# A change to a kernel

A Trainium2 kernel in raw Bass. Each change is traced through the code before it is run; then its result is given, and at the end why.

## The inputs

From the reference program:

~~~python
D_MODEL = 2048
BATCH = 1
SEQ = 512
DEPTH = 1
DEC_BATCH = 8
DEC_SEQ = 1
PAST_LEN = 1024
PAGE_SIZE = 128
N_HEADS = 16
HEAD_DIM = 64
ATTN_WIDTH = N_HEADS * HEAD_DIM
IDX_HEADS = 16
IDX_DIM = 64
TOPK_MAX = 256
POOL_WINDOWS = (2, 4, 8, 16)
POOL_GROUPS = 4
POOL_WIDTH = D_MODEL // 2
POOL_GROUP_WIDTH = POOL_WIDTH // POOL_GROUPS
POOL_STATE_LEN = 15
D_FF = 4 * D_MODEL
Q_BLOCK = 128
EPS = 1e-6
IN_WIDTHS = (ATTN_WIDTH, ATTN_WIDTH, ATTN_WIDTH, IDX_HEADS * IDX_DIM, IDX_DIM, IDX_HEADS, POOL_WIDTH, D_MODEL, D_MODEL)
N_IN = 3 * ATTN_WIDTH + IDX_HEADS * IDX_DIM + IDX_DIM + IDX_HEADS + POOL_WIDTH + 2 * D_MODEL
kernel_name = 'dsa_pool_gated_hybrid'
_drawn_inputs = setup_inputs
def setup_inputs(seed: int = 0) -> dict:
    key = jax.random.key(seed)
    ks = jax.random.split(key, 20)
    f32 = jnp.float32
    n_pages = PAST_LEN // PAGE_SIZE
    n_used = DEC_BATCH * n_pages
    n_pool = n_used + max(1, n_used // 4)
    def nrm(k, shape, scale):
        return jax.random.normal(k, shape, f32) * scale
    page_table = jax.random.permutation(ks[6], n_pool)[:n_used].reshape(DEC_BATCH, n_pages).astype(jnp.int32)
    return {
        'x_prompt': nrm(ks[0], (BATCH, SEQ, D_MODEL), 1.0),
        'x_sample': nrm(ks[1], (DEC_BATCH, DEC_SEQ, D_MODEL), 1.0),
        'cache_k': nrm(ks[2], (DEPTH, n_pool, PAGE_SIZE, N_HEADS, HEAD_DIM), 1.0),
        'cache_v': nrm(ks[3], (DEPTH, n_pool, PAGE_SIZE, N_HEADS, HEAD_DIM), 1.0),
        'cache_kidx': nrm(ks[4], (DEPTH, n_pool, PAGE_SIZE, IDX_DIM), 1.0),
        'state_pool': nrm(ks[5], (DEPTH, DEC_BATCH, POOL_STATE_LEN, POOL_WIDTH), 1.0),
        'page_table': page_table,
        'norm_mix_g': 1.0 + nrm(ks[7], (DEPTH, D_MODEL), 0.1),
        'w_in': nrm(ks[8], (DEPTH, D_MODEL, N_IN), D_MODEL ** -0.5),
        'b_gate': nrm(ks[9], (DEPTH, 2, D_MODEL), 0.1),
        'w_attn_out': nrm(ks[10], (DEPTH, ATTN_WIDTH, D_MODEL), ATTN_WIDTH ** -0.5),
        'w_pool_group': nrm(ks[11], (DEPTH, POOL_GROUPS, POOL_GROUP_WIDTH, POOL_GROUP_WIDTH), POOL_GROUP_WIDTH ** -0.5),
        'pool_scale': 1.0 + nrm(ks[12], (DEPTH, POOL_WIDTH), 0.1),
        'w_pool_out': nrm(ks[13], (DEPTH, POOL_WIDTH, D_MODEL), POOL_WIDTH ** -0.5),
        'w_out': nrm(ks[14], (DEPTH, D_MODEL, D_MODEL), D_MODEL ** -0.5),
        'norm_ffn_g': 1.0 + nrm(ks[15], (DEPTH, D_MODEL), 0.1),
        'w_up': nrm(ks[16], (DEPTH, D_MODEL, D_FF), D_MODEL ** -0.5),
        'w_down': nrm(ks[17], (DEPTH, D_FF, D_MODEL), D_FF ** -0.5),
        'norm_final_g': 1.0 + nrm(ks[18], (D_MODEL,), 0.1),
    }
def setup_inputs(seed=0):
    import zlib
    import numpy as np
    out = dict(_drawn_inputs(seed))
    spreads = {}
    factors = {'b_gate': 2.983}
    for name, (base, spread) in spreads.items():
        noise = np.random.default_rng([zlib.crc32(name.encode()), seed]).standard_normal(out[name].shape)
        drawn = base * np.exp(spread * noise) if base else spread * noise
        out[name] = __import__('jax').numpy.asarray(drawn.astype(out[name].dtype))
    for name, factor in factors.items():
        out[name] = (out[name] * factor).astype(out[name].dtype)
    return out
~~~

## The kernel

This version passes the check below. Parts that the changes do not touch are left out, as marked.

~~~python
from contextlib import ExitStack
import concourse.bass as bass
from concourse import mybir
F32 = mybir.dt.float32
F32R = mybir.dt.float32r
I32 = mybir.dt.int32
U32 = mybir.dt.uint32
ALU = mybir.AluOpType
ACT = mybir.ActivationFunctionType
AX = mybir.AxisListType
P = 128
D = 2048
SEQ = 512
# ... lines 14 to 19 left out
HD = 64
AW = NH * HD
NJ = AW // P
PW = 1024
NSTATE = 15
FF = 4 * D
EPS = 1e-6
KD = D // P
HC = SEQ // 2 + NB // 2
HP = SEQ // 2
# ... lines 30 to 39 left out
N_U = 1
N_QI = N_U + PW // 256
N_GA = N_QI + AW // 256
GA_PAIRS = 4
N_QKV = N_GA + GA_PAIRS
# ... lines 45 to 58 left out
def program(nc, x_prompt, x_sample, cache_k, cache_v, cache_kidx, state_pool, page_table, norm_mix_g, w_in,
# ... lines 60 to 63 left out
    def sem(name):
        return ctx.enter_context(nc.semaphore(name))
    base = (nc.sbuf_base + 31) // 32 * 32
    R1 = 65536
    R2 = R1 + 66560
    R2C = R2 + 33280
    SM = R2 + 66560
    def at(name, shape, dt, off):
        return nc.alloc_sbuf_tensor_at(name, shape, dt, offset=base + off)
# ... lines 73 to 89 left out
    xt = at("xt", [P, 4, D], F32, R2)
    xs = at("xs", [4, 2, D], F32, R2 + 32768)
    mgh = at("mgh", [P, KD, 2, HC], F32R, R2)
    mgl = at("mgl", [P, KD, 2, HC], F32R, R2 + 33280)
    z2h = at("z2h", [P, KD, 2, HC], F32R, R2)
# ... lines 95 to 101 stand in the diff
    BOFF = [0, 128, 384, 768]
    blk_bias = [bias[:, BOFF[i]:BOFF[i] + P * (i + 1)] for i in range(4)]
    ub = at("ub", [P, 3, 528], F32, R2C + 5120)
    wpg = at("wpg", [P, 4, 2, 256], F32, R2C + 11456)
    st = at("st", [NB * NSTATE, PW], F32, R2C + 19648)
    selw = at("selw", [NB * NSTATE, 4, NB], F32, R2C + 23744)
    corr = at("corr", [P, 4, 16], F32, R2C + 23872)
    kiT = at("kiT", [P, SEQ], F32, R2C + 24128)
    wiT = at("wiT", [P, SEQ], F32, R2C + 26176)
    kg = at("kg", [P, 2, 512], F32, R2C + 28224)
    rl = at("rl", [P, 2, SEQ], F32, R2C + 5120)
    kT2 = at("kT2", [P, 2, 512], F32, R2C + 9216)
    rS = at("rS", [P, 512], F32, R2C + 13312)
    w128 = at("w128", [P, NB, NH], F32, R2C + 15360)
    SC = at("SC", [P, 2, NB, 4], F32, R2C + 15872)
# ... lines 117 to 123 stand in the diff
    pr = at("pr", [P, 2, SEQ], F32, R2C + 19456)
    pT = at("pT", [P, 2, SEQ], F32, R2C + 23552)
    on = at("on", [P, 4, P], F32, R2C + 27648)
    kn = at("kn", [P, 4, P], F32, R2C + 29696)
    kv = at("kv", [P, 4, AW], F32, R2C)
    qb = at("qb", [P, 2, AW], F32, R2C + 16384)
    prod = at("prod", [P, AW], F32, R2C + 24576)
    vN = at("vN", [NB, AW], F32, R2C + 28672)
    ident = at("ident", [P, P], F32, SM)
    ones = at("ones", [P, P], F32, SM + 512)
    vecT = at("vecT", [P, 72], F32, SM + 1024)
    gst = at("gst", [P, 2, 2, HC], F32, SM + 1312)
    scS = at("scS", [NB, PAST + 1], F32, SM + 5472)
    gab = at("gab", [P, 2, 2, 2, HC], F32, SM + 1312)
    gax = at("gax", [P, 2, 2, HC], F32, SM + 9632)
    ga = (gab[:, 0], gax)
    gb = gab[:, 1]
    ssum = at("ssum", [P, 2, HC], F32, SM + 9632)
    rvar = at("rvar", [P, 2, HC], F32, SM + 11712)
    Sall = at("Sall", [P, 2, P], F32, SM + 5472)
    pS = at("pS", [P, 257], F32, SM + 6496)
    hmask = at("hmask", [P, NH], F32, SM + 7552)
    bmask = at("bmask", [P, NB], F32, SM + 7616)
# ... lines 147 to 153 stand in the diff
        n = 4
        for s in shape[1:]:
            n *= s
# ... lines 157 to 161 left out
    qS = small("qS", [P, NJ, NB])
    kS = small("kS", [P, NJ, NB])
    vS = small("vS", [P, NJ, NB])
    ws = small("ws", [P, NJ, NB])
    utail = small("utail", [P, NJ, NSTATE])
    qiB = small("qiB", [P, 2, NJ, NB])
# ... lines 168 to 171 left out
    kiNs = small("kiNs", [NB, HD])
# ... lines 173 to 191 left out
    off, top = top, SM + 14170
# ... lines 193 to 199 left out
    idxf = at("idxf", [NB, TOPK_S], F32, R2C + 32256)
    rowf = at("rowf", [NB, TOPK_S], F32, SM + 8576)
    posf = at("posf", [NB, 2, TOPK_S], F32, R2C + 5120)
# ... lines 203 to 208 stand in the diff
    win = w_in[0].rearrange("(k p) n -> p k n", p=P)
    wao = w_attn_out[0].rearrange("(k p) n -> p k n", p=P)
    wpo = w_pool_out[0].rearrange("(k p) n -> p k n", p=P)
# ... lines 212 to 226 left out
    pe_halves = sem("pe_halves")
    drained = [sem("drained0"), sem("drained1")]
# ... lines 229 to 246 left out
    s_kid = sem("indexer_keys_copied_over")
    s_wi = sem("indexer_weights_written")
    s_nt = sem("natural_transposed")
    s_nd = sem("natural_drained")
# ... lines 251 to 258 stand in the diff
    s_kgt = sem("page_keys_transposed")
    s_kgd = sem("page_keys_drained")
    s_isc = sem("indexer_products")
# ... lines 262 to 269 left out
    s_row = sem("rows_computed")
# ... lines 271 to 273 left out
    s_gout = [sem("gates_stored0"), sem("gates_stored1")]
# ... lines 275 to 277 left out
    s_sc = sem("scores_ready")
# ... lines 279 to 339 left out
    class Order:
# ... lines 341 to 345 left out
        def wait(self):
            self.eng.wait_ge(self.s, self.n if self.it is None else self.it * self.per + self.n)
# ... lines 348 to 356 left out
    def wide(u_half):
# ... lines 358 to 365 left out
    STEPS = [(jj, i, hh) for jj in range(2) for i in range(4) for hh in range(2)]
    def qkv_timeline():
        ev = []
        for n, name in enumerate(["q0", "q1", "k0", "k1", "v0", "v1", "g0", "g1"]):
            for s in range(16):
                ev.append((16 * n + s, "unit", (n, s)))
            ev.append((16 * n + 16.5, "drain", (n, name)))
        for x in range(TOP_PER):
            ev.append((16.6 + 16 * (x // 3) + 0.1 * (x % 3), "top", x))
        for jj in range(2):
# ... lines 376 to 399 left out
    def _(sp):
        sp.dma_start(xs[:, :, :], xsm).then_inc(s_x[4], 16)
        sp.dma_start(xt[:, 0, :], xpr[:, 0, :]).then_inc(s_x[0], 16)
        for r, v in ((0, norm_mix_g), (16, norm_ffn_g)):
            sp.dma_start(vec[r:r + 16, :], v[0].rearrange("(k p) -> k p", p=P)).then_inc(s_vec, 16)
        sp.dma_start(vec[32:64, :], b_gate[0].rearrange("g (k p) -> (g k) p", p=P)).then_inc(s_vec, 16)
        sp.dma_start(vec[64:72, :], pool_scale[0].rearrange("(k p) -> k p", p=P)).then_inc(s_vec, 16)
        for t in range(1, 4):
            sp.dma_start(xt[:, t, :], xpr[:, t, :]).then_inc(s_x[t], 16)
        def slot_free(n):
            sp.wait_ge(lo_done, n * 2 - 2)
        def load(n, par, dst, src):
            sp.dma_start(dst, src).then_inc(raw_in[par], 16)
# ... lines 413 to 418 left out
        sp.dma_start(tabI[:, :], page_table).then_inc(s_tab, 16)
        with nc.allow_non_contiguous_dma(reason="64 table entries"):
            for g in range(NPG):
                sp.dma_start(tabG[16 * g:16 * g + 16, :],
                             page_table[:, g:g + 1].rearrange("b g -> g b").to_broadcast([16, NB])).then_inc(s_tabg, 16)
        sp.dma_start(st[:, :], st_in.rearrange("b r c -> (b r) c")).then_inc(s_st, 16)
        sp.wait_ge(s_xT, KD)
        sp.dma_start(wpg[:, :, :, :], w_pool_group[0].rearrange("g (k p) n -> p g k n", p=P)).then_inc(s_wpg, 16)
        sp.dma_start(pool_sample[0, :, 0:NSTATE - 1, :], st_in[:, 1:NSTATE, :]).then_inc(s_sto, 16)
        for m in range(1, 4):
            slot_free(N_U + m)
            load(N_U + m, (N_U + m) % 2, wide_dst((N_U + m) % 2), win[:, :, OFF_U + 256 * m:OFF_U + 256 * m + 256])
        with sp.Fori(0, 2) as it:
            for k in range(2):
                n = it * 2 + (N_QI + k)
                slot_free(n)
                par = (N_QI + k) % 2
                load(n, par, wide_dst(par), win[:, :, bass.ds(it * 512 + (OFF_QI + 256 * k), 256)])
        with sp.Fori(0, GA_PAIRS // 2) as it:
            for k in range(2):
                n = it * 2 + (N_GA + k)
                slot_free(n)
                par = (N_GA + k) % 2
                load(n, par, wide_dst(par), win[:, :, bass.ds(it * 512 + (OFF_G + 256 * (GATES_A + k)), 256)])
        with sp.Fori(0, QKV_IT) as it:
            for k, o in enumerate((OFF_Q, OFF_K, OFF_V, OFF_G + 256 * GATES_Q)):
                n = it * 4 + (N_QKV + k)
                slot_free(n)
                par = (N_QKV + k) % 2
                load(n, par, wide_dst(par), win[:, :, bass.ds(it * 256 + o, 256)])
# ... lines 449 to 454 stand in the diff
            for k in range(2):
                n = it * 2 + (N_C + k)
                slot_free(n)
                par = (N_C + k) % 2
                for f, w in enumerate((wao, wpo)):
                    sp.dma_start(tall_dst(par)[:, :, 256 * f:256 * f + 256],
                                 w[:, :, bass.ds(it * 512 + 256 * k, 256)]).then_inc(raw_in[par], 16)
        with sp.Fori(0, D_PAIRS // 2) as it:
# ... lines 463 to 467 left out
        with sp.Fori(0, E_GROUPS) as it:
# ... lines 469 to 478 left out
        sp.wait_ge(pe_halves, 2 * (2 * N_E + (E_GROUPS - 1) * 2 * E_PAIRS + 2 * UP_PAIRS))
        sp.dma_start(gfin[:, :], norm_final_g.rearrange("(o d) -> o d", o=1).to_broadcast([P, D])).then_inc(s_gf, 16)
        for t in range(5):
            sp.wait_ge(s_yn, t + 1)
            if t < 4:
                sp.dma_start(y_prompt[0, P * t:P * t + P, :], yrow[:, t % 2, :]).then_inc(s_yo[t % 2], 16)
            else:
                sp.dma_start(y_sample[:, 0, :], yrow[0:NB, 0, :]).then_inc(s_yo[0], 16)
        sp.wait_ge(s_yo[0], 48)
        sp.wait_ge(s_yo[1], 32)
        sp.wait_ge(s_sto, 16)
# ... lines 490 to 496 left out
    def _(act):
        def split_high(u, kind="wide", it=None, per=0):
            n = u // 2
            due = landed(n)
            if it is None:
                act.wait_ge(raw_in[n % 2], due)
                if u > 2:
                    act.wait_ge(pe_halves, 2 * (u - 1))
            else:
                act.wait_ge(raw_in[n % 2], it * (landed(n + per // 2) - due) + due)
                act.wait_ge(pe_halves, it * (2 * per) + 2 * (u - 1))
            act.activation(part(hi, kind, u), raw_unit(kind, u), ACT.Copy).then_inc(hi_done, 1)
# ... lines 509 to 515 left out
        for n, (row, q, rows_, arrived) in enumerate(X_ROWS):
            if arrived is not None:
# ... lines 518 to 528 left out
        for a, b, src in PIECES:
            ins = act.activation(part(hi, "wide", 1)[:, :, a:b], rx[:, :, src], ACT.Copy)
        ins.then_inc(hi_done, 2)
        act.wait_ge(s_vecd, 1)
        for m in range(KD):
            act.wait_ge(s_xT, m + 1)
# ... lines 535 to 565 stand in the diff
                act.wait_ge(s_ssc, b - 1)
            act.activation(kT2[:, b % 2, :], AB[:, 2, :], ACT.Copy).then_inc(s_kgd, 1)
        def gate(u, slot, stored, bias_ap, dst, it=None, per=0):
            if it is None:
                act.wait_ge(pe_halves, 2 * (u + 1))
            else:
                act.wait_ge(pe_halves, it * (2 * per) + 2 * (u + 1))
            act.wait_ge(s_gout[slot], stored + 16)
            hold()
            act.activation(gst[:, slot, :, :], PP[:, u % 2, :, 0:HC], ACT.Sigmoid, bias=bias_ap)\
                .then_inc(drained[u % 2], 1)
            if it is None:
                act.wait_ge(drained[u % 2], u // 2 + 1)
            else:
                act.wait_ge(drained[u % 2], it * (per // 2) + (u // 2 + 1))
            act.dma_start(dst, rows(gst[:, slot, :, :])).then_inc(s_gout[slot], 16)
        with act.Fori(0, GA_PAIRS // 2) as it:
            for k in range(4):
                split_high(2 * N_GA + k + 1, "wide", it, 4)
                gate(2 * N_GA + k, k % 2, it * 32 + 16 * (k // 2), vecT[:, bass.ds(it * 4 + (32 + k), 1)],
                     g_dram[it * 4 + k], it, 4)
        with act.Fori(0, QKV_IT) as it:
# ... lines 588 to 593 stand in the diff
                         vecT[:, bass.ds(it * 2 + (32 + 2 * GATES_Q + s), 1)],
                         g_dram[it * 2 + (2 * GATES_Q + s)], it, 8)
                elif kind == "turn":
                    jj, i, hh = STEPS[x]
# ... lines 598 to 600 left out
                elif kind == "knat":
                    act.wait_ge(s_a3d, it * A3_PER + (A3_AT[(kind, x)] + 2))
                    act.dma_start(kout[:, :, bass.ds(it * 256 + P * x, P)], kn[:, :, :]).then_inc(s_ko, 16)
                elif kind == "vnat":
                    act.wait_ge(s_a3d, it * A3_PER + (A3_AT[(kind, x)] + 2))
                    act.dma_start(vout[:, :, bass.ds(it * 256 + P * x, P)], vn[:, x, :, :]).then_inc(s_vo, 16)
        for m in range(2 * GB_PAIRS):
            u = 2 * N_GB + m
            split_high(u + 1, "wide" if m < 2 * GB_PAIRS - 1 else "tall")
            gate(u, m % 2, 16 * (GA_PAIRS + QKV_IT + m // 2), vecT[:, 32 + 2 * GATES_B + m:33 + 2 * GATES_B + m],
                 g_dram[2 * GATES_B + m])
            if m == 8:
                act.wait_ge(s_smx, 1)
                act.activation(pS[:, :], pS[:, :], ACT.Exp, scale=HD ** -0.5, bias=nm[:, 0:1],
                               accum_out=rs[:, 0:1]).then_inc(s_sex, 1)
        act.wait_ge(pe_halves, 4 * N_C)
# ... lines 617 to 622 stand in the diff
            act.dma_start(ga[par].rearrange("p m f c -> p m (f c)"),
                          g_dram[bass.ds(c * 2, 2)].rearrange("m p c -> p m c")).then_inc(s_ga[par], 16)
        def load_gates_b(c):
            act.dma_start(gb.rearrange("p m f c -> p m (f c)"),
                          g_dram[bass.ds(c * 2 + KD, 2)].rearrange("m p c -> p m c")).then_inc(s_gb, 16)
        act.wait_ge(s_gout[0], 16 * (KD + 1))
        act.wait_ge(s_gout[1], 16 * (KD + 1))
# ... lines 630 to 632 left out
        def split_next(k, it):
            if isinstance(it, int):
                u = 4 * it + k + 1
                split_high(2 * N_C + u, "tall" if u < 2 * C_PAIRS else "wide")
            else:
                split_high(2 * N_C + k + 1, "tall", it, 4)
        def merge(it, kk, more):
# ... lines 640 to 642 left out
            for e in range(2):
                act.wait_ge(s_m, it * 4 + (2 * kk + e + 1))
                hold()
                act.activation(mgh[:, it * 4 + (2 * kk + e), :, :], ga[kk][:, e, :, :], ACT.Copy).then_inc(s_mh, 1)
# ... lines 647 to 667 left out
        def residual(k, it, last, end=False):
# ... lines 669 to 674 left out
            act.activation(h[:, it * 4 + k, :, :], AB[:, 0:2, 0:HC], ACT.Copy).then_inc(s_xrd, 1)
            if not last:
                residual_in(it * 4 + (k + 2), k % 2)
            if end:
                act.wait_ge(pe_halves, 4 * N_E)
                for m in range(2):
                    ffn_high(m)
            act.wait_ge(drained[k % 2], it * 2 + (DR_D + k // 2 + 1))
            hold()
            act.activation(sq[:, k % 2, :, :], h[:, it * 4 + k, :, :], ACT.Square).then_inc(s_hsq, 1)
        act.wait_ge(pe_halves, 4 * N_D)
# ... lines 686 to 695 left out
        def group(it, last):
            for c in range(2 * E_PAIRS):
# ... lines 698 to 704 left out
                if c < 2 * UP_PAIRS:
                    act.wait_ge(pe_halves, it * (4 * E_PAIRS) + 2 * (2 * N_E + c + 1))
                    act.activation(gab[:, 0, c % 2, :, :], PP[:, c % 2, :, 0:HC], ACT.Relu)\
                        .then_inc(drained[c % 2], 1)
                    act.wait_ge(s_rq, it * NJ + (c + 1))
                    act.activation(fh[:, c, :, :], gab[:, 1, c % 2, :, :], ACT.Copy).then_inc(s_fh, 1)
# ... lines 711 to 726 left out
    def _(pool):
        def split_low(u, kind="wide", it=None, per=0):
            pool.wait_ge(hi_done, u + 1 if it is None else it * per + (u + 1))
            pool.tensor_tensor(part(lo, kind, u), raw_unit(kind, u), part(hi, kind, u).bitcast(F32), ALU.subtract)\
                .then_inc(lo_done, 1)
# ... lines 732 to 743 left out
        for g in range(4):
            v = selw[:, g, :]
            pool.affine_select(out=v, in_=v, compare_op=ALU.is_ge, fill=0.0, base=(2 << g) - 16,
                               pattern=[[-NSTATE, NB]], channel_multiplier=1).then_inc(p_ord, 1)
            n += 1
            pool.wait_ge(p_ord, n)
            ins = pool.affine_select(out=v, in_=v, compare_op=ALU.is_ge, fill=0.0, base=NSTATE - 1,
                                     pattern=[[NSTATE, NB]], channel_multiplier=-1)
# ... lines 752 to 754 left out
        for a, b, src in PIECES:
            ins = pool.tensor_tensor(part(lo, "wide", 1)[:, :, a:b], rx[:, :, src],
                                     part(hi, "wide", 1)[:, :, a:b].bitcast(F32), ALU.subtract)
        ins.then_inc(lo_done, 2)
        split_low(2)
# ... lines 760 to 762 left out
        pool.wait_ge(p_ord, n)
        def causal(i):
            v = blk_bias[i][:, P * i:P * i + P]
# ... lines 766 to 773 stand in the diff
            pool.indirect_dma_start(out=kg[:, b % 2, :], out_offset=None, in_=kic_rows,
                                    in_offset=bass.IndirectOffsetOnAxis(ap=gidI[:, b:b + 1], axis=0))\
                .then_inc(s_kg[b % 2], 16)
# ... lines 777 to 786 stand in the diff
        for b in range(2, NB):
            gather_ki(b)
        with pool.Fori(0, GA_PAIRS // 2) as it:
            for k in range(4):
                split_low(2 * N_GA + k + 1, "wide", it, 4)
        with pool.Fori(0, QKV_IT) as it:
            for k in range(8):
                split_low(2 * N_QKV + k + 1, "wide", it, 8)
# ... lines 795 to 809 left out
        for m in range(2 * GB_PAIRS):
            if m < 2 * GB_PAIRS - 1:
                split_low(2 * N_GB + m + 1)
# ... lines 813 to 868 left out
    def _(dve):
        order = Order(dve, v_ord)
        then = order.then
        def halves(t):
            return t.rearrange("p (f c) -> p f c", f=2)
# ... lines 874 to 888 left out
        dve.tensor_copy(vecT[:, :], PP[:, 1, 1, 0:72]).then_inc(s_vecd, 1)
        dve.wait_ge(s_vecd, 1)
        for m in range(KD):
            dve.wait_ge(s_zh, m + 1)
            dve.scalar_tensor_tensor(out=zl[:, m, :, :], in0=x_banks(m), scalar=vecT[:, m:m + 1],
                                     in1=zh[:, m, :, :].bitcast(F32), op0=ALU.mult, op1=ALU.subtract)\
# ... lines 895 to 905 left out
        then(dve.tensor_tensor(dlt[:, 1:NPG], tabF[:, 1:NPG], tabF[:, 0:NPG - 1], ALU.subtract))
        then(dve.tensor_scalar(dlt[:, 1:NPG], dlt[:, 1:NPG], -1.0, float(PAGE), ALU.add, ALU.mult))
        for k in range(3):
            order.mark(dve.memset(ub[:, k, 0:16], 0.0))
        order.wait()
# ... lines 911 to 917 stand in the diff
        dve.tensor_scalar(wS[WI, :].rearrange("p (f c) -> p f c", f=2), PP[WI, 1, :, HP:HC], sc, None, ALU.mult)\
            .then_inc(drained[1], 1)
# ... lines 920 to 927 left out
        def group_out(g):
            dve.wait_ge(s_grp, g + 1)
            for e in range(2):
                ins = dve.tensor_scalar(poolT[:, 2 * g + e, :, :], AB[:, 2 * e:2 * e + 2, 0:HC],
                                        vecT[:, 64 + 2 * g + e:65 + 2 * g + e], None, ALU.mult)
            ins.then_inc(s_grpd, 1)
        ki_natural()
        for j in range(NJ):
            u, g = 2 * N_U + j, j // 2
            w = 2 << g
            dve.wait_ge(pe_halves, 2 * (u + 1))
            order.mark(dve.tensor_copy(halves(ub[:, 0, 16:528]), PP[:, u % 2, :, 0:HP]))
            dve.tensor_copy(uS[:, j, :].rearrange("p (f c) -> p f c", f=2), PP[:, u % 2, :, HP:HC])\
                .then_inc(drained[u % 2], 1)
            dve.wait_ge(drained[u % 2], u // 2 + 1)
            order.mark(dve.tensor_copy(utail[:, j, :], ub[:, 0, 528 - NSTATE:528]))
# ... lines 944 to 950 left out
            order.mark(dve.scalar_tensor_tensor(out=poolT[:, j, :, 0:HP], in0=halves(ub[:, cur, 16:528]),
                                                scalar=1.0 / w, in1=halves(ub[:, 0, 16:528]), op0=ALU.mult,
                                                op1=ALU.subtract))
            then(dve.tensor_tensor(ws[:, j, :], ws[:, j, :], uS[:, j, :], ALU.add))
            dve.scalar_tensor_tensor(out=poolT[:, j, :, HP:HC], in0=ws[:, j, :].rearrange("p (f c) -> p f c", f=2),
                                     scalar=1.0 / w, in1=uS[:, j, :].rearrange("p (f c) -> p f c", f=2),
# ... lines 957 to 974 stand in the diff
        for c in range(48):
            i, hd = 1 + c // 16, c % 16
            w = P * (i + 1)
            col = wN[:, i, (hd % 2) * 8 + hd // 2:(hd % 2) * 8 + hd // 2 + 1]
            dve.wait_ge(s_irl, c + 1)
            if hd == 0:
# ... lines 981 to 1008 left out
        for i in range(1, 4):
            dve.wait_ge(s_msk, i + 1)
            with dve.Fori(0, TOPK_P // 8) as it:
                dve.max(m8[:, :], blk_bias[i])
                dve.drain()
                dve.match_replace(blk_bias[i], m8[:, :], blk_bias[i], TAKEN)
                dve.drain()
# ... lines 1016 to 1019 left out
        with dve.Fori(0, QKV_IT) as it:
            order.enter(it, 16)
# ... lines 1022 to 1030 stand in the diff
                    dve.max(m8[0:NB, :], scS[:, :])
                    dve.drain()
                    dve.max_index(i8[:, :], m8[0:NB, :], scS[:, :])
                    dve.drain()
                    dve.match_replace(scS[:, :], m8[0:NB, :], scS[:, :], TAKEN)
                    dve.tensor_copy(idxf[:, bass.ds(it * (8 * TOP_PER) + 8 * x, 8)], i8[:, :])
                    dve.drain()
                elif kind in ("knat", "vnat"):
# ... lines 1039 to 1042 left out
                elif kind == "score":
                    jj, i, hh = STEPS[x]
                    w = P * (i + 1)
                    dve.wait_ge(s_sc, it * 16 + (x + 1))
                    dve.memset(dheld[:, x:x + 1], 0.0)
                    dve.tensor_tensor_reduce(out=pr[:, x % 2, 0:w], in0=AB[:, x % 2, 0:w], in1=blk_bias[i],
                                             scale=-(HD ** -0.5), scalar=3e38, op0=ALU.add, op1=ALU.min,
                                             accum_out=nm[:, x % 2:x % 2 + 1]).then_inc(s_mx, 1)
                elif kind == "turn":
                    jj, i, hh = STEPS[x]
# ... lines 1053 to 1056 left out
                elif kind == "pv":
                    jj, i, hh = STEPS[x]
# ... lines 1059 to 1062 left out
                elif kind == "oT":
                    jj, i, hh = STEPS[x]
# ... lines 1065 to 1079 left out
        ins.then_inc(s_row, 1)
# ... lines 1081 to 1111 left out
        dve.tensor_scalar(nm[:, 0:1], nm[:, 1:2], -(HD ** -0.5), None, ALU.mult).then_inc(s_smx, 1)
# ... lines 1113 to 1124 left out
        dve.tensor_tensor(prod[:, :].rearrange("p (h d) -> p h d", d=HD),
                          AB[:, 2:4, :].rearrange("p f (h d) -> p (f h) d", d=HD),
                          hmask[:, :].unsqueeze(2).to_broadcast([P, NH, HD]), ALU.mult).then_inc(s_so, 1)
# ... lines 1128 to 1132 left out
        for j in range(2 * NJ):
            full, high, low = (attnT, ath, atl) if j < NJ else (poolT, plh, pll)
            dve.wait_ge(s_ch, j + 1)
            dve.tensor_tensor(low[:, j % NJ, :, :], full[:, j % NJ, :, :], high[:, j % NJ, :, :].bitcast(F32),
                              ALU.subtract).then_inc(s_cl, 1)
        with dve.Fori(0, C_PAIRS // 2) as it:
            for kk in range(2):
                for f in range(2):
# ... lines 1141 to 1143 left out
                    for e in range(2):
                        dve.wait_ge(pe_halves, it * 8 + (2 * u + 1 + e))
                        dve.tensor_tensor(g[:, e, :, :], PP[:, e, :, 0:HC], g[:, e, :, :], ALU.mult)\
                            .then_inc(drained[e], 1)
                for e in range(2):
                    dve.wait_ge(drained[e], it * 4 + (N_C + 2 * kk + 2))
# ... lines 1150 to 1156 left out
        dve.wait_ge(pe_halves, 4 * N_D)
        dve.wait_ge(s_ml, KD)
        then(dve.memset(ssum[:, :, :], 0.0))
        def add_product(k, it):
            dve.wait_ge(s_xrd, it * 4 + (k + 2))
            dve.wait_ge(pe_halves, it * 8 + 2 * (2 * N_D + k + 1))
            hm = h[:, it * 4 + k, :, :]
            dve.tensor_tensor(hm, PP[:, k % 2, :, 0:HC], hm, ALU.add).then_inc(drained[k % 2], 1)
# ... lines 1165 to 1176 left out
        for m in range(KD):
            if m == 3:
                add_squares(3, KD // 4 - 1)
            if m == KD - 1:
                dve.wait_ge(drained[1], DR_D + D_PAIRS)
# ... lines 1182 to 1188 left out
        with dve.Fori(0, E_GROUPS) as it:
            order.enter(it, 2 * UP_PAIRS)
            for c in range(2 * UP_PAIRS):
                dve.wait_ge(drained[c % 2], it * (UP_PAIRS + 2 * DN_PAIRS) + (DR_E + c // 2 + 1))
# ... lines 1193 to 1197 left out
                dve.tensor_tensor(fl[:, c, :, :], gab[:, 1, c % 2, :, :], fh[:, c, :, :].bitcast(F32),
                                  ALU.subtract).then_inc(s_fl, 1)
                dve.wait_ge(s_fl, it * NJ + (c + 1))
            for c in range(2 * DN_PAIRS):
                u = 2 * N_E + 2 * UP_PAIRS + c
                for e in range(2):
                    hm = h[:, 2 * c + e, :, :]
                    dve.wait_ge(pe_halves, it * (4 * E_PAIRS) + (2 * u + 1 + e))
                    dve.tensor_tensor(hm, PP[:, e, :, 0:HC], hm, ALU.add).then_inc(drained[e], 1)
            last = UP_PAIRS + 2 * DN_PAIRS
            for e in range(2):
                dve.wait_ge(drained[e], it * last + (DR_E + last))
            order.leave(E_GROUPS)
        dve.tensor_copy(hS[:, :, :].rearrange("p m (f c) -> p m f c", f=2), h[:, :, :, HP:HC]).then_inc(s_hs, 1)
# ... lines 1212 to 1224 left out
    def _(pe):
        def at_(it, a, b):
            return b if it is None else it * a + b
        def unit(u, kind, moving, tiles_before, it=None, per=0, dper=0, hooks=None, ready=None,
                 counts=2):
            pe.wait_ge(lo_done, at_(it, per, u + 1))
            h_w, l_w = part(hi, kind, u), part(lo, kind, u)
            nk, cols = (KD, 1) if kind == "wide" else (8, 2)
            for e in range(cols):
                slot = u % 2 if kind == "wide" else e
                nb = tiles_before[slot] if kind == "wide" else tiles_before[slot]
                if it is not None or nb:
                    pe.wait_ge(drained[slot], at_(it, dper, nb))
                for k in range(nk):
                    if ready:
                        ready(k)
                    mh, ml = moving(k)
                    for n, (w, a) in enumerate(((h_w, mh), (h_w, ml), (l_w, mh))):
                        for f in range(2):
                            mm = pe.matmul(PP[:, slot, f, 0:HC], w[:, k, P * e:P * e + P], a[:, f, :],
                                           start=(k == 0 and n == 0), stop=(k == nk - 1 and n == 2))
                    if k == nk - 1:
# ... lines 1247 to 1252 stand in the diff
            return [(u + 1) // 2, u // 2]
        pe.wait_ge(s_const, 1)
        pe.wait_ge(s_vec, 64)
        pe.transpose(PP[:, 1, 1, 0:72], vec[:, :], ident[0:72, 0:72]).then_inc(s_vecT, 1)
        pe.wait_ge(s_xn, 6)
        def x_turn(m):
# ... lines 1259 to 1264 left out
            for f in range(2):
                mm = pe.transpose(bank[:, f, HP:HC], xs[:, f, c], ident[0:4, 0:4])
# ... lines 1267 to 1269 left out
        unit(1, "wide", z, [0, 0], ready=lambda k: pe.wait_ge(s_zl, k + 1), counts=4,
             hooks={m - 3: (lambda m=m: x_turn(m)) for m in range(3, KD)})
# ... lines 1272 to 1278 left out
        def naturals_ki():
            pe.wait_ge(drained[0], 1)
            pe.wait_ge(drained[1], 1)
            for t in range(4):
                pe.transpose(AB[:, 0, HD * t:HD * t + HD], kiT[0:HD, P * t:P * t + P], ident[0:HD, 0:HD])
                pe.transpose(AB[:, 0, 320 + NH * t:320 + NH * t + NH], wiT[WI, P * t:P * t + P], ident[WI, WI])
            pe.transpose(AB[0:NB, 0, 256:320], kiS[0:HD, :], ident[0:HD, 0:HD])
            pe.transpose(AB[0:NB, 0, 384:400], wS[WI, :], ident[WI, WI]).then_inc(s_nt, 1)
        def pool_group(g):
            pe.wait_ge(s_mix, 2 * g + 2)
            pe.wait_ge(s_wpg, 16)
            if g == 0:
                pe.wait_ge(s_nd, 1)
                pe.wait_ge(s_wsd, 1)
            else:
                pe.wait_ge(s_grpd, g)
            for e in range(2):
                for f in range(2):
                    for k in range(2):
                        mm = pe.matmul(AB[:, 2 * e + f, 0:HC], wpg[:, g, k, P * e:P * e + P],
                                       poolT[:, 2 * g + k, f, :], start=(k == 0), stop=(k == 1))
            mm.then_inc(s_grp, 1)
# ... lines 1301 to 1310 stand in the diff
        for j in range(NJ):
            mm = pe.transpose(AB[0:NB, 2 + j // 4, P * (j % 4):P * (j % 4) + P], uS[:, j, :], ident[:, :])
        mm.then_inc(s_nt, 1)
# ... lines 1314 to 1327 stand in the diff
        pe.wait_ge(s_irl, 48)
        pe.wait_ge(s_qib, 32)
        def turn_ki(b):
# ... lines 1331 to 1337 left out
        for b in range(NB):
# ... lines 1339 to 1341 left out
            for c in range(4):
                for r in range(2):
                    mm = pe.matmul(AB[:, r, 64 * b + 16 * c:64 * b + 16 * c + 16],
                                   kT2[HD * r:HD * r + HD, b % 2, P * c:P * c + P],
                                   qiB[HD * r:HD * r + HD, :, :, b].rearrange("p r j -> p (r j)"), start=True,
# ... lines 1347 to 1352 left out
        pe.matmul(AB[0:NB, 0, 0:P], kiS[0:HD, :], qiB[0:HD, :, :, :].rearrange("p r j b -> p (r j b)"), start=True,
                  stop=True).then_inc(s_sst, 1)
        with pe.Fori(0, GA_PAIRS // 2) as it:
            for k in range(4):
                unit(2 * N_GA + k, "wide", z, before(2 * N_GA + k), it, 4, 2)
        pe.wait_ge(s_ssd, 1)
        with pe.Fori(0, QKV_IT) as it:
            def a3_turn(kind, x):
                pe.wait_ge(s_a3d, it * A3_PER + (A3_AT[(kind, x)] + 1))
            def side(kind, x):
                if kind == "knat":
                    a3_turn(kind, x)
                    pe.wait_ge(drained[x % 2], it * 4 + ((2 * N_QKV + 2 + x) // 2 + 1))
                    for t in range(4):
                        mm = pe.transpose(AB[:, 3, P * t:P * t + P], kT[:, x, P * t:P * t + P], ident[:, :])
                    mm.then_inc(s_a3, 1)
                elif kind == "vnat":
                    a3_turn(kind, x)
                    pe.wait_ge(drained[x % 2], it * 4 + ((2 * N_QKV + 4 + x) // 2 + 1))
                    for t in range(4):
                        mm = pe.transpose(AB[:, 3, P * t:P * t + P], vT[:, P * t:P * t + P], ident[:, :])
                    mm.then_inc(s_a3, 1)
                elif kind == "score":
# ... lines 1376 to 1383 stand in the diff
                    pe.wait_ge(s_ptd, it * 16 + (x + 1))
                    for t in range(i + 1):
                        mm = pe.transpose(AB[:, 2, P * t:P * t + P], pr[:, x % 2, P * t:P * t + P], ident[:, :])
                    mm.then_inc(s_pt, 1)
                elif kind == "pv":
                    jj, i, hh = STEPS[x]
                    a3_turn(kind, x)
                    pe.wait_ge(s_ptd, it * 16 + (x + 2))
                    for t in range(i + 1):
                        mm = pe.matmul(AB[:, 3, 0:HD], pT[:, x % 2, P * t:P * t + P],
                                       vn[:, jj, t, HD * hh:HD * hh + HD], start=(t == 0), stop=(t == i))
                    mm.then_inc(s_a3, 1)
                elif kind == "oT":
                    jj, i, hh = STEPS[x]
                    a3_turn(kind, x)
                    pe.transpose(AB[:, 3, 0:P], on[:, i, :], ident[:, :]).then_inc(s_a3, 1)
            events = [(k, x) for _, k, x in TIMELINE if k not in ("drain", "top")]
            groups, unit_of = {}, None
            for k, x in events:
                if k == "unit":
# ... lines 1404 to 1407 left out
            for n in range(8):
                hooks = {s: (lambda g=groups[(n, s)]: [side(k, x) for k, x in g]) for s in range(16) if groups[(n, s)]}
                unit(2 * N_QKV + n, "wide", z, before(2 * N_QKV + n), it, 8, 4, hooks)
        def rows_turn():
            pe.wait_ge(s_row, 1)
# ... lines 1413 to 1467 left out
        def merge_in(f):
            high, low = ((ath, atl), (plh, pll))[f]
# ... lines 1470 to 1500 left out
        def group(it, first):
            for c in range(2 * UP_PAIRS):
                def ready(k):
                    pe.wait_ge(s_z2l, k + 1)
                unit(2 * N_E + c, "wide", lambda k: (z2h[:, k], z2l[:, k]), [DR_E + (c + 1) // 2, DR_E + c // 2], it,
                     2 * E_PAIRS, per, ready=ready if first and c == 0 else None,
                     hooks={8: square_sums} if first and c == 0 else None)
# ... lines 1508 to 1516 left out
        for e in range(2):
            pe.wait_ge(drained[e], DR_E + E_GROUPS * per)
# ... lines 1519 to 1551 left out
~~~

## The check

Each version is built for the chip and then run in the instruction-level simulator with its race detector on. The run must end, and the outputs must be finite and agree with the reference within bounds. A version can fail by a data race, a semaphore race, a deadlock, NaN or inf, wrong values, a read of memory that it has not written, or a refusal by the build. The simulator fills memory that was never written with NaN and refuses most reads of bytes that still belong to an earlier tile.

## Change 1, to the kernel above

~~~diff
--- before.py
+++ after.py
@@ -95,7 +95,8 @@
     z2l = at("z2l", [P, KD, 2, HC], F32R, R2 + 33280)
     gfin = at("gfin", [P, D], F32, R2)
     ysq = at("ysq", [P, D], F32, R2 + 8192)
-    qiT = at("qiT", [P, NJ, SEQ], F32, R2)
+    qih = at("qih", [P, NJ, SEQ], F32R, R2)
+    qil = at("qil", [P, NJ, SEQ], F32R, R2 + 16640)
     attnT = at("attnT", [P, NJ, 2, HC], F32, R2)
     poolT = at("poolT", [P, NJ, 2, HC], F32, R2 + 16640)
     bias = at("bias", [P, 1280], F32, R2C)
@@ -117,7 +118,12 @@
     wd = at("wd", [P, NB, NH], F32, R2C + 16128)
     snt = at("snt", [NB, NH, NB], F32, R2C + 16640)
     kin = at("kin", [P, 4, HD], F32, SM + 5472)
-    qT = at("qT", [P, 2, SEQ], F32, R2C + 5120)
+    kih = at("kih", [P, SEQ], F32R, SM + 1312)
+    kil = at("kil", [P, SEQ], F32R, SM + 1312 + 2048)
+    qh = at("qh", [P, 2, SEQ], F32R, R2C + 5120)
+    ql = at("ql", [P, 2, SEQ], F32R, R2 + 16640)
+    kh = at("kh", [P, 2, SEQ], F32R, R2 + 20736)
+    kl = at("kl", [P, 2, SEQ], F32R, R2 + 24832)
     kT = at("kT", [P, 2, SEQ], F32, R2C + 9216)
     vT = at("vT", [P, SEQ], F32, R2C + 13312)
     vn = at("vn", [P, 2, 4, P], F32, R2C + 15360)
@@ -147,7 +153,7 @@
     pz = at("pz", [P, 2, NB, P], F32, R2C + 16384)
     vec = at("vec", [72, P], F32, SM + 5472)
     uNs = at("uNs", [NB, PW], F32, R2C + 19648)
-    uNp = gst[0:NSTATE].rearrange("p s f c -> p (s f c)")[:, 0:PW]
+    uNp = at("uNp", [NSTATE, PW], F32, R2C + 9216)
     off, top = SM + 9632, SM + 9632 + 4160
     def small(name, shape, dt=F32):
         nonlocal off
@@ -203,6 +209,7 @@
     PP = ctx.enter_context(nc.psum_tensor("PP", [P, 2, 2, 512], F32))
     AB = ctx.enter_context(nc.psum_tensor("AB", [P, 4, 512], F32))
     g_dram = nc.dram_tensor("gates_scratch", [4 * KD // 2, P, 2 * HC], F32, kind="Internal").ap()
+    p_dram = nc.dram_tensor("pooling_scratch", [P, NJ * 2 * HC], F32, kind="Internal").ap()
     q_dram = nc.dram_tensor("q_scratch", [NB, AW], F32, kind="Internal").ap()
     sn_dram = nc.dram_tensor("snew_scratch", [NB, NH], F32, kind="Internal").ap()
     pn_dram = nc.dram_tensor("pnew_scratch", [NB, NH], F32, kind="Internal").ap()
@@ -251,8 +258,12 @@
     s_mix = sem("pool_mixed")
     s_grp = sem("pool_group_multiplied")
     s_grpd = sem("pool_group_drained")
-    s_ut = sem("u_tails_written")
-    s_qi = sem("indexer_queries_written")
+    s_ps = [sem(f"pool_group_stored{g}") for g in range(4)]
+    s_pl = sem("pooling_outputs_in")
+    s_kih = sem("indexer_keys_high")
+    s_kil = sem("indexer_keys_low")
+    s_qih = sem("indexer_queries_high")
+    s_qkh = sem("query_or_key_high")
     s_qib = sem("indexer_queries_copied_over")
     s_gid = sem("page_rows_ready")
     s_kg = [sem("page_keys_in0"), sem("page_keys_in1")]
@@ -449,6 +460,9 @@
         for m in range(GB_PAIRS):
             n = N_GB + m
             slot_free(n)
+            if m == 2:
+                sp.wait_ge(s_row, 1)
+                sp.dma_start(poolT[:, :, :, :].rearrange("p j f c -> p (j f c)"), p_dram).then_inc(s_pl, 16)
             c = OFF_G + 256 * (GATES_B + m)
             load(n, n % 2, wide_dst(n % 2), win[:, :, c:c + 256])
         with sp.Fori(0, C_PAIRS // 2) as it:
@@ -535,31 +549,43 @@
             act.activation(zh[:, m, :, :], x_banks(m), ACT.Copy, scale=vecT[:, m:m + 1]).then_inc(s_zh, 1)
             if m == 5:
                 split_high(2)
-        act.wait_ge(drained[1], 1)
-        act.dma_start(kiT[HD:P, :], kiT[0:HD, :]).then_inc(s_kid, 16)
+        def queries_high(j):
+            act.wait_ge(pe_halves, 2 * (2 * N_QI + j + 1))
+            act.activation(qih[:, j, :].rearrange("p (f c) -> p f c", f=2), PP[:, j % 2, :, 0:HP], ACT.Copy)\
+                .then_inc(s_qih, 1)
+        act.wait_ge(pe_halves, 4)
+        act.activation(kih[0:HD, :].rearrange("p (f c) -> p f c", f=2), PP[0:HD, 1, :, 0:HP], ACT.Copy)\
+            .then_inc(s_kih, 1)
+        act.wait_ge(s_kih, 1)
+        act.dma_start(kih[HD:P, :].bitcast(F32), kih[0:HD, :].bitcast(F32)).then_inc(s_kid, 16)
+        act.wait_ge(s_kil, 1)
+        act.dma_start(kil[HD:P, :].bitcast(F32), kil[0:HD, :].bitcast(F32)).then_inc(s_kid, 16)
         for u in range(2 * N_U + 1, 2 * N_QI):
             split_high(u)
             if u == 2 * N_U + 2:
                 act.wait_ge(s_nd, 1)
                 act.dma_start(kiout, kin[:, :, :]).then_inc(s_ko, 16)
                 act.dma_start(kidx_sample[0, :, 0, :], kiNs[:, :]).then_inc(s_vo, 16)
-        with act.Fori(0, 2) as it:
-            for k in range(4):
-                split_high(2 * N_QI + k, "wide", it, 4)
+        for j in range(NJ):
+            split_high(2 * N_QI + j)
+            if j:
+                queries_high(j - 1)
+        split_high(2 * N_GA)
+        queries_high(NJ - 1)
         act.wait_ge(drained[0], N_GA)
         act.wait_ge(drained[1], N_GA)
         act.dma_start(qiB[HD:P, 0, :, :], qiB[0:HD, 0, :, :]).then_inc(s_qib, 16)
         act.dma_start(qiB[0:HD, 1, :, :], qiB[HD:P, 1, :, :]).then_inc(s_qib, 16)
         act.wait_ge(s_nd, 2)
-        act.dma_start(pool_prompt[0, 0], uNp).then_inc(s_gout[0], 16)
+        act.dma_start(pool_prompt[0, 0], uNp[:, :]).then_inc(s_gout[0], 16)
         act.dma_start(pool_sample[0, :, NSTATE - 1, :], uNs[:, :]).then_inc(s_gout[1], 16)
-        split_high(2 * N_GA)
         for c in range(48):
             act.wait_ge(s_isc, c + 1)
             if c >= 2:
                 act.wait_ge(s_iac, c - 1)
             w = P * (1 + c // 16 + 1)
             act.activation(rl[:, c % 2, 0:w], AB[:, c % 2, 0:w], ACT.Relu).then_inc(s_irl, 1)
+        act.wait_ge(s_gout[0], 16)
         for b in range(NB):
             act.wait_ge(s_kgt, b + 1)
             if b >= 2:
@@ -588,6 +614,11 @@
             for t, kind, x in TIMELINE:
                 if kind == "unit" and x[1] == 1:
                     split_high(2 * N_QKV + x[0] + 1, "wide", it, 8)
+                elif kind == "drain" and x[0] < 4:
+                    jj = x[0] % 2
+                    act.wait_ge(pe_halves, it * 16 + 2 * (2 * N_QKV + x[0] + 1))
+                    act.activation((qh if x[0] < 2 else kh)[:, jj, :].rearrange("p (f c) -> p f c", f=2),
+                                   PP[:, jj, :, 0:HP], ACT.Copy).then_inc(s_qkh, 1)
                 elif kind == "drain" and x[0] >= 6:
                     s = x[0] - 6
                     gate(2 * N_QKV + x[0], s, it * 16 + 16 * GA_PAIRS,
@@ -617,6 +648,7 @@
         act.wait_ge(s_att, 2)
         for j in range(NJ):
             act.activation(ath[:, j, :, :], attnT[:, j, :, :], ACT.Copy).then_inc(s_ch, 1)
+        act.wait_ge(s_pl, 16)
         for j in range(NJ):
             act.activation(plh[:, j, :, :], poolT[:, j, :, :], ACT.Copy).then_inc(s_ch, 1)
         def load_gates_a(c, par):
@@ -766,8 +798,15 @@
             pool.affine_select(out=v, in_=v, compare_op=ALU.is_ge, fill=NEG, base=0, pattern=[[-1, P]],
                                channel_multiplier=1).then_inc(s_msk, 1)
         causal(0)
+        def store_group(g):
+            pool.wait_ge(s_grpd, g + 1)
+            c = 2 * g * 2 * HC
+            pool.dma_start(p_dram[:, c:c + 4 * HC], poolT[:, 2 * g:2 * g + 2, :, :].rearrange("p j f c -> p (j f c)"))\
+                .then_inc(s_ps[g], 16)
         for u in range(2 * N_U + 1, 2 * N_QI):
             split_low(u)
+            if u in (2 * N_U + 4, 2 * N_U + 6):
+                store_group((u - 2 * N_U) // 2 - 2)
         def gather_ki(b):
             if b >= 2:
                 pool.wait_ge(s_kgt, b - 1)
@@ -777,10 +816,10 @@
         pool.wait_ge(s_gid, 1)
         gather_ki(0)
         gather_ki(1)
-        with pool.Fori(0, 2) as it:
-            for k in range(4):
-                split_low(2 * N_QI + k, "wide", it, 4)
-        split_low(2 * N_GA)
+        for u in range(2 * N_QI, 2 * N_GA + 1):
+            split_low(u)
+            if u in (2 * N_QI, 2 * N_QI + 2):
+                store_group(2 + (u - 2 * N_QI) // 2)
         for i in range(1, 4):
             pool.wait_ge(s_iac, 16 * i)
             causal(i)
@@ -911,7 +950,10 @@
         dve.wait_ge(s_zl, KD)
         dve.memset(dheld[:, 0:1], 0.0).then_inc(drained[0], 1)
         dve.wait_ge(pe_halves, 4)
+        dve.wait_ge(s_kih, 1)
         dve.tensor_copy(halves(kiT[0:HD, :]), PP[0:HD, 1, :, 0:HP])
+        dve.tensor_tensor(halves(kil[0:HD, :]), PP[0:HD, 1, :, 0:HP], halves(kih[0:HD, :]).bitcast(F32), ALU.subtract)\
+            .then_inc(s_kil, 1)
         dve.tensor_copy(kiS[0:HD, :].rearrange("p (f c) -> p f c", f=2), PP[0:HD, 1, :, HP:HC])
         sc = (NH ** -0.5) * (HD ** -0.5)
         dve.tensor_scalar(halves(wiT[WI, :]), PP[WI, 1, :, 0:HP], sc, None, ALU.mult)
@@ -957,18 +999,19 @@
                                      op0=ALU.mult, op1=ALU.subtract).then_inc(s_mix, 1)
             if j in (2, 4, 6):
                 group_out(j // 2 - 1)
-        with dve.Fori(0, 2) as it:
-            for k in range(4):
-                u = 2 * N_QI + k
-                dve.wait_ge(pe_halves, it * 8 + 2 * (u + 1))
-                dve.tensor_copy(halves(qiT[:, it * 4 + k, :]), PP[:, u % 2, :, 0:HP])
-                dve.tensor_copy(qiB[0:HD, 0, it * 4 + k, :].rearrange("p (f c) -> p f c", f=2),
-                                PP[0:HD, u % 2, :, HP:HC])
-                dve.tensor_copy(qiB[HD:P, 1, it * 4 + k, :].rearrange("p (f c) -> p f c", f=2),
-                                PP[HD:P, u % 2, :, HP:HC]).then_inc(drained[u % 2], 1)
-        group_out(3)
+        for j in range(NJ):
+            u = 2 * N_QI + j
+            dve.wait_ge(s_ps[j // 2], 16)
+            dve.wait_ge(s_qih, j + 1)
+            dve.tensor_tensor(halves(qil[:, j, :]), PP[:, u % 2, :, 0:HP], halves(qih[:, j, :]).bitcast(F32),
+                              ALU.subtract)
+            dve.tensor_copy(qiB[0:HD, 0, j, :].rearrange("p (f c) -> p f c", f=2), PP[0:HD, u % 2, :, HP:HC])
+            dve.tensor_copy(qiB[HD:P, 1, j, :].rearrange("p (f c) -> p f c", f=2), PP[HD:P, u % 2, :, HP:HC])\
+                .then_inc(drained[u % 2], 1)
+            if j == 0:
+                group_out(3)
         dve.wait_ge(s_nt, 2)
-        dve.tensor_copy(uNp, AB[0:NSTATE, 0:2, :].rearrange("p f c -> p (f c)"))
+        dve.tensor_copy(uNp[:, :], AB[0:NSTATE, 0:2, :].rearrange("p f c -> p (f c)"))
         dve.tensor_copy(uNs[:, :], AB[0:NB, 2:4, :].rearrange("p f c -> p (f c)")).then_inc(s_nd, 1)
         dve.tensor_tensor(wd[WI, :, :], ident[WI, WI].unsqueeze(1).to_broadcast([NH, NB, NH]),
                           wS[WI, :].unsqueeze(2).to_broadcast([NH, NB, NH]), ALU.mult).then_inc(s_wbc, 1)
@@ -1022,9 +1065,17 @@
             for t, kind, x in TIMELINE:
                 if kind == "drain" and x[0] < 6:
                     u, jj = 2 * N_QKV + x[0], x[0] % 2
-                    big, few = {"q": (qT[:, jj, :], qS), "k": (kT[:, jj, :], kS), "v": (vT[:, :], vS)}[x[1][0]]
-                    dve.wait_ge(pe_halves, it * 16 + 2 * (u + 1))
-                    dve.tensor_copy(halves(big), PP[:, u % 2, :, 0:HP])
+                    big, few = {"q": (None, qS), "k": (kT[:, jj, :], kS), "v": (vT[:, :], vS)}[x[1][0]]
+                    if x[0] < 4:
+                        dve.wait_ge(s_qkh, it * 4 + (x[0] + 1))
+                    else:
+                        dve.wait_ge(pe_halves, it * 16 + 2 * (u + 1))
+                    if big is not None:
+                        dve.tensor_copy(halves(big), PP[:, u % 2, :, 0:HP])
+                    if x[0] < 4:
+                        high, low = ((qh, ql), (kh, kl))[x[0] // 2]
+                        dve.tensor_tensor(halves(low[:, jj, :]), PP[:, jj, :, 0:HP], halves(high[:, jj, :]).bitcast(F32),
+                                          ALU.subtract)
                     dve.tensor_copy(few[:, it * 2 + jj, :].rearrange("p (f c) -> p f c", f=2),
                                     PP[:, u % 2, :, HP:HC]).then_inc(drained[u % 2], 1)
                 elif kind == "top":
@@ -1247,6 +1298,10 @@
                         mm.then_inc(pe_halves, counts if kind == "wide" else 1)
                     if hooks and e == 0 and k in hooks:
                         hooks[k]()
+        def split_product(out, sta, stas, mov, movs):
+            for n, (a, b) in enumerate(((0, 0), (1, 0), (0, 1))):
+                mm = pe.matmul(out, sta(stas[a]), mov(movs[b]), start=(n == 0), stop=(n == 2))
+            return mm
         def z(k):
             return zh[:, k], zl[:, k]
         def before(u):
@@ -1301,10 +1356,9 @@
         for j in range(NJ):
             hooks = {2: state_windows, 5: naturals_ki} if j == 0 else {12: (lambda g=j // 2 - 1: pool_group(g))} if j in (2, 4, 6) else None
             unit(2 * N_U + j, "wide", z, before(2 * N_U + j), hooks=hooks)
-        with pe.Fori(0, 2) as it:
-            for k in range(4):
-                unit(2 * N_QI + k, "wide", z, before(2 * N_QI + k), it, 4, 2)
-        pool_group(3)
+        for j in range(NJ):
+            unit(2 * N_QI + j, "wide", z, before(2 * N_QI + j),
+                 hooks={2: lambda: pool_group(3)} if j == 1 else None)
         pe.wait_ge(s_grpd, 4)
         for j in range(NJ):
             pe.transpose(AB[0:NSTATE, j // 4, P * (j % 4):P * (j % 4) + P], utail[:, j, :], ident[:, :])
@@ -1314,14 +1368,14 @@
         pe.wait_ge(drained[0], N_GA)
         pe.wait_ge(drained[1], N_GA)
         pe.wait_ge(s_nd, 2)
-        pe.wait_ge(s_kid, 16)
+        pe.wait_ge(s_kid, 32)
         for c in range(48):
             i, hd = 1 + c // 16, c % 16
             r = HD * (hd % 2)
             if c >= 2:
                 pe.wait_ge(s_irl, c - 1)
-            pe.matmul(AB[:, c % 2, 0:P * (i + 1)], qiT[r:r + HD, hd // 2, P * i:P * i + P],
-                      kiT[r:r + HD, 0:P * (i + 1)], start=True, stop=True).then_inc(s_isc, 1)
+            split_product(AB[:, c % 2, 0:P * (i + 1)], lambda t: t[r:r + HD, hd // 2, P * i:P * i + P], (qih, qil),
+                          lambda t: t[r:r + HD, 0:P * (i + 1)], (kih, kil)).then_inc(s_isc, 1)
         pe.wait_ge(s_wbc, 1)
         pe.matmul(AB[:, 3, 0:NB * NH], ones[WI, :], wd[WI, :, :].rearrange("p b h -> p (b h)"), start=True,
                   stop=True).then_inc(s_wbd, 1)
@@ -1376,8 +1430,8 @@
                     jj, i, hh = STEPS[x]
                     pe.wait_ge(s_mx, it * 16 + max(x, 1))
                     r = HD * hh
-                    pe.matmul(AB[:, x % 2, 0:P * (i + 1)], qT[r:r + HD, jj, P * i:P * i + P],
-                              kT[r:r + HD, jj, 0:P * (i + 1)], start=True, stop=True).then_inc(s_sc, 1)
+                    split_product(AB[:, x % 2, 0:P * (i + 1)], lambda t: t[r:r + HD, jj, P * i:P * i + P], (qh, ql),
+                                  lambda t: t[r:r + HD, jj, 0:P * (i + 1)], (kh, kl)).then_inc(s_sc, 1)
                 elif kind == "turn":
                     jj, i, hh = STEPS[x]
                     pe.wait_ge(s_ex, it * 16 + (x + 1))
~~~

### Trace

1. The hunks, in order.
- Buffers: `qiT` becomes F32R `qih` (R2) and `qil` (R2+16640); new F32R `kih`, `kil` (SM+1312, SM+3360), `qh`, `ql`, `kh`, `kl`; `uNp` moves to R2C+9216.
- New DRAM `p_dram`; semaphores `s_ps[0..3]`, `s_pl`, `s_kih`, `s_kil`, `s_qih`, `s_qkh` added, `s_ut`, `s_qi` removed.
- SP: reload of `poolT` from `p_dram` at m == 2, after `s_row`.
- ACT: `kih` copy from PP slot 1, two DMAs on `s_kid`, `queries_high`, loop unrolled, wait on `s_gout[0]`, copies into `qh`/`kh`, wait on `s_pl`.
- Pool: `store_group`, loop unrolled.
- DVE: writes `kil`, `qil`, `ql`, `kl`; `group_out(3)` moves to j == 0.
- PE: `split_product` with F32R operands; `pool_group(3)` becomes a hook; `s_kid` wait 32.

2. Constants. N_U = 1, N_QI = 5, N_GA = 9, N_QKV = 13; HP = 256, HC = 260. Unit 1 counts 4, so `pe_halves` is 2(u+1) after unit u.

3. Byte ranges. `qil` covers R2+16640..33024, inside `poolT` (16640..33280). `qil[:, j]` ends at 2048(j+1); pool group g ends at 4160(g+1). `ql`, `kh`, `kl` cover 16640..28928, also inside `poolT`. `kih`/`kil` cover SM+1312..5408, inside `gst` (to 5472). `uNp` covers R2C+9216..13312, over the end of `ub` (to 11456), `wpg`, `kT2` and the last 0 bytes of `rl` (5120..9216, disjoint).

4. Do ACT and DVE meet on PP slot 1 after unit 1? ACT copies after `pe_halves >= 4`; DVE has `dve.wait_ge(s_kih, 1)` before all its reads, and `drained[1]` comes from the last DVE read. Closed by that wait. The DMA of `kih` follows `act.wait_ge(s_kih, 1)`, that of `kil` follows `s_kil`; PE waits for the full 32, with no intermediate wait printed.

5. Does `qil` overwrite `poolT` before it is saved? j = 0 writes 0..2048 (group 0, `s_ps[0]`); j = 2 writes 4096..6144, groups 0 and 1, with `s_ps[0]` waited earlier and `s_ps[1]` now; j = 4 writes 8192..10240, groups 1 and 2; j = 7 writes 14336..16384, group 3, `s_ps[3]`. Each store waits `s_grpd >= g+1`, which follows PE's reads of that group. `pool_group(3)` reads 12480..16640, touched first by j = 6, after `s_ps[3]`. No overlap escapes.

6. Can the new chain lock? Pool stores group 0 at u = 6, 1 at u = 8, 2 at u = 10, 3 at u = 12. `group_out(0)` runs after DVE j = 2 (u = 4) and the hook in unit 4 at k = 12 needs `s_mix >= 2`; group 1 comes with unit 6, group 2 with unit 8, each needing `lo_done` values already given. Group 3: unit 11 needs `lo_done >= 12` (split_low(11), before the store), `drained[1] >= 5` (unit 9), hook needs `s_mix >= 8`, `s_grpd >= 3`. DVE j = 0 needs `s_qih >= 1`: ACT does split_high(11), needing `pe_halves >= 20`, then queries_high(0) needing 22, unit 10. Then `group_out(3)` waits `s_grp >= 4` from unit 11. Pool at u = 12 stores group 3, then split_low(13). Unit 12 needs `drained[0] >= 6`: memset, u = 2, 4, 6, 8, 10 give 6. ACT's split_high(18) needs `pe_halves >= 34` (unit 16), then queries_high(7) needs 36; unit 17 needs only `lo_done >= 18`. All waits can be met.

7. PP slot in `queries_high(j)`: u = 10+j, slot j % 2 matches; DVE reads after `s_qih >= j+1`; PE reuses after `drained`. `qih` replaces `qiT` at the same bytes, written after unit 10 completes. The s_qih wait subsumes the removed `pe_halves` wait.

8. Is `uNp` safe at its new place? DVE writes it after `s_nt >= 2`, issued by PE after `s_grpd >= 4`, so `wpg` reads are over; DVE's reads of `ub` precede `s_mix >= 8`, which PE waited on. ACT's DMA reads it after `s_nd >= 2`; ACT overwrites the bytes as `kT2` only after `act.wait_ge(s_gout[0], 16)`. No gate store is in flight yet, so that 16 is unambiguous.

9. Does `gate` overwrite `kih`/`kil` too early? First gate is u = 18, after `pe_halves >= 38`; the indexer matmuls precede unit 18 on PE, and the Trainium skill, PSUM — Partial Sum Buffer, states matmuls start and complete in program order. ACT has also waited `s_isc >= 48`. Closed.

10. QKV loop. ACT writes `qh[:, jj]` after `pe_halves >= it*16 + 2(26+x+1)`, so the previous trip's score matmuls have finished provided they lie in the previous trip's hooks; the timeline lines are left out. DVE waits `s_qkh >= it*4 + x+1`, and the score steps, which relied on `drained` for `qT`/`kT`, get `ql`/`kl` under the same increment. `qh` lies over `rl` and R2C+5120; DVE's reads of `rl` precede `s_ssd`, which PE waits on before unit 26. `posf` shares R2C+5120; its accesses are left out. `ql`, `kh`, `kl` overwrite `qil`, read last before unit 18.

11. Reload of `poolT`. SP at m == 2 has `slot_free(31)`: `lo_done >= 60` with N_GB = 29, plus `s_row >= 1`, which DVE raises after its QKV loop, having waited on every `s_sc`. So `ql`/`kh`/`kl` readers are done; ACT's `kh` writes precede `s_qkh`, waited by DVE. The stores into `p_dram` precede via DVE's `s_ps` waits. Does `s_row` need weights behind m == 2? Its producer lines are partly left out; it follows the QKV loop, whose loads are already issued. ACT reads after `s_pl >= 16`; DVE's read follows `s_ch`.

12. Operand legality of the DMAs. `kih[HD:P, :].bitcast(F32)` on both sides is float32 to float32, so no cast; the Trainium skill, DMA: Bandwidth & Descriptors, says a float32r destination always casts and needs GpSimd, which the bitcast avoids. The upper half of `kih`/`kil` is thus written by a float32 DMA and read by an F32R matmul; whether the build accepts that producer, the Trainium skill does not say. The `p_dram` store from Pool moves 128 rows of 4160 bytes, plain.

13. `split_product`. Both operands start at partition r (0 or 64), K = 64, M = 128, N up to 512: one bank. Three matmuls form one group, `start` on the first, the increment on the last. Lambdas are called at once, so r, i, hd are current. Row tiles 0 and 64 alternate with c % 2, hence different banks; within a group the row tile is fixed. Terms high·high, low·high, high·low drop only low·low, small against top-k margins.

14. Same-engine neighbours. DVE's `kil` subtract reads `kih` (ACT, waited) and PSUM; it does not read `kiT`. One PSUM input each, SBUF input starting at partition 0. Removed `s_ut`, `s_qi` have no printed use.

15. Weighing. No printed line yields a race, a lock or a stale read. The riskiest new access is DVE's write of `qil` over `poolT`, closed by `dve.wait_ge(s_ps[j // 2], 16)`, with the reload closed by `sp.wait_ge(s_row, 1)`. Remaining possibilities, not certain: a build refusal of F32R matmul operands written by a float32 DMA, then top-k drift. The forecast is a pass.

Verdict before the run: it passes the check (chance of passing: 57 in 100).

### Result

The version passed the check.

## Why change 1 passed

A near version failed with a data race:

~~~text
PsumBankConflict: PSUM bank conflict (core 0): DVE READ(PP) and the earlier Activation READ(PP) both use PSUM bank 0, partitions 0-31, and nothing orders them: the earlier instruction is Activation instruction #160 and engine DVE is only synchronized with Activation instructions through #158.
Prior Instruction I-1008 : ACT Activation wait:S[pe_halves]>=R[Activation_tmp_1005] out=[dt.float32r@kh_99_set:[[1024, 128], [1, 512]]] in=[dt.float32@PP_set:[[2048, 128], [512, 2], [1, 256]], 0, 1, 0] func=ActivationFunctionType.Copy  update:S[query_or_key_high]++1
[cut]
~~~

From that version to this one:

~~~diff
--- before.py
+++ after.py
@@ -1067,10 +1067,12 @@
                     u, jj = 2 * N_QKV + x[0], x[0] % 2
                     big, few = {"q": (None, qS), "k": (kT[:, jj, :], kS), "v": (vT[:, :], vS)}[x[1][0]]
-                    dve.wait_ge(pe_halves, it * 16 + 2 * (u + 1))
+                    if x[0] < 4:
+                        dve.wait_ge(s_qkh, it * 4 + (x[0] + 1))
+                    else:
+                        dve.wait_ge(pe_halves, it * 16 + 2 * (u + 1))
                     if big is not None:
                         dve.tensor_copy(halves(big), PP[:, u % 2, :, 0:HP])
                     if x[0] < 4:
                         high, low = ((qh, ql), (kh, kl))[x[0] // 2]
-                        dve.wait_ge(s_qkh, it * 4 + (x[0] + 1))
                         dve.tensor_tensor(halves(low[:, jj, :]), PP[:, jj, :, 0:HP], halves(high[:, jj, :]).bitcast(F32),
                                           ALU.subtract)
~~~

The change adds a second reader of PP for the q and k units in the QKV loop. For x[0] = 0 to 3, ACT copies `PP[:, jj, :, 0:HP]` into `qh` or `kh`, and DVE reads the same slot for `kT`, `ql`/`kl` and `qS`/`kS`. Both reads become possible at the same `pe_halves` value. The rule comes from the Trainium skill, "PSUM — Partial Sum Buffer": two engines on one bank and quadrant at once collide, reads against reads included.

The line that keeps it right is `dve.wait_ge(s_qkh, it * 4 + (x[0] + 1))`, placed before every DVE read of the slot. ACT raises `s_qkh` on its copy, after its own `pe_halves` wait, so this wait covers PE too.

The near version had that wait after `dve.tensor_copy(halves(big), PP[:, u % 2, :, 0:HP])`. For q, `big` is None and nothing ran early. For k0, x[0] = 2 and u = 28, slot 0: the copy into `kT` waited only on `pe_halves`. The message names I-1008, the ACT copy into `kh`, in bank 0, with DVE synchronized only through #158 against #160. The DVE instruction is cut from the message, but in the near version the `kT` copy is the only DVE read of that slot standing before the `s_qkh` wait, and the diff moves the wait ahead of it. The pass settles nothing about the chip; not run there.

The trace in hindsight. Steps 4, 7 and 10 decided it: each ACT copy from PP is waited on before DVE reads that slot. Step 10 quoted the `s_qkh` wait without asking the bank question, and step 15 ranked `qil` over `poolT` as riskiest. Step 6 is false in "unit 17 needs only `lo_done >= 18`": `unit` also waits on `drained[1] >= 8`, which DVE gives after unit 15, so the conclusion holds. Step 14 stands; step 13's "small against top-k margins" was a guess. Steps 10 and 11 rested on left-out lines (timeline, `posf`, `s_ssd`, `s_row`, N_GB = 29). The result settles, for the build and simulator, both doubts: here the F32R operands `kih`/`kil`, whose upper halves are written by a float32 DMA from SBUF to SBUF, are accepted, and the outputs stay within bounds.

To carry over. When a change adds a second engine reading a PSUM slot, check that the wait ordering the two engines stands before the first read of that bank in every branch, not only before the instruction that consumes the other engine's output. Two reads from different engines on one bank and quadrant conflict.
